# A change to a kernel

A Trainium2 kernel in Tile. Each change is traced through the code before it is run; then its result is given, and at the end why.

## The inputs

From the reference program:

~~~python
D_MODEL = 2048
BATCH = 1
SEQ = 512
DEPTH = 1
CONV_WIDTH = D_MODEL // 2
CONV_K = 3
HEAD_DIM = 128
ATTN_WIDTH = D_MODEL // 2
N_HEADS = ATTN_WIDTH // HEAD_DIM
D_FF = 4 * D_MODEL
BLOCK_Q = 128
EPS = 1e-6
SPLIT_SIZES = (CONV_WIDTH, CONV_WIDTH, CONV_WIDTH,
               ATTN_WIDTH, ATTN_WIDTH, ATTN_WIDTH,
               N_HEADS, D_MODEL, D_MODEL)
IN_COLS = sum(SPLIT_SIZES)
SPLIT_POINTS = tuple(int(v) for v in np.cumsum(SPLIT_SIZES)[:-1])
kernel_name = "hybrid_conv_fox_gated_block"
_drawn_inputs = setup_inputs
def setup_inputs(seed: int = 0) -> dict:
    key = jax.random.key(seed)
    ks = jax.random.split(key, 14)
    nrm = jax.random.normal
    x = nrm(ks[0], (BATCH, SEQ, D_MODEL), jnp.float32)
    g_mix = 1.0 + 0.02 * nrm(ks[1], (DEPTH, D_MODEL), jnp.float32)
    w_in = nrm(ks[2], (DEPTH, D_MODEL, IN_COLS), jnp.float32) * D_MODEL ** -0.5
    b_f = 2.0 + 0.5 * nrm(ks[3], (DEPTH, N_HEADS), jnp.float32)
    b_gate = 0.02 * nrm(ks[4], (DEPTH, 2 * D_MODEL), jnp.float32)
    conv_w = nrm(ks[5], (DEPTH, CONV_K, CONV_WIDTH), jnp.float32) * CONV_K ** -0.5
    w_conv_out = nrm(ks[6], (DEPTH, CONV_WIDTH, D_MODEL), jnp.float32) * CONV_WIDTH ** -0.5
    w_attn_out = nrm(ks[7], (DEPTH, ATTN_WIDTH, D_MODEL), jnp.float32) * ATTN_WIDTH ** -0.5
    w_mix_out = nrm(ks[8], (DEPTH, D_MODEL, D_MODEL), jnp.float32) * D_MODEL ** -0.5
    g_mlp = 1.0 + 0.02 * nrm(ks[9], (DEPTH, D_MODEL), jnp.float32)
    w_ff1 = nrm(ks[10], (DEPTH, D_MODEL, D_FF), jnp.float32) * D_MODEL ** -0.5
    w_ff2 = nrm(ks[11], (DEPTH, D_FF, D_MODEL), jnp.float32) * D_FF ** -0.5
    g_final = 1.0 + 0.02 * nrm(ks[12], (D_MODEL,), jnp.float32)
    return {"x": x, "g_mix": g_mix, "w_in": w_in, "b_f": b_f, "b_gate": b_gate,
            "conv_w": conv_w, "w_conv_out": w_conv_out, "w_attn_out": w_attn_out,
            "w_mix_out": w_mix_out, "g_mlp": g_mlp, "w_ff1": w_ff1, "w_ff2": w_ff2,
            "g_final": g_final}
def setup_inputs(seed=0):
    import zlib
    import numpy as np
    out = dict(_drawn_inputs(seed))
    spreads = {}
    factors = {'g_mix': 2.867, 'b_gate': 8.0, 'g_mlp': 11.716, 'g_final': 8.474}
    for name, (base, spread) in spreads.items():
        noise = np.random.default_rng([zlib.crc32(name.encode()), seed]).standard_normal(out[name].shape)
        drawn = base * np.exp(spread * noise) if base else spread * noise
        out[name] = __import__('jax').numpy.asarray(drawn.astype(out[name].dtype))
    for name, factor in factors.items():
        out[name] = (out[name] * factor).astype(out[name].dtype)
    return out
~~~

## The kernel

This version passes the check below.

~~~python
from contextlib import ExitStack
import concourse.bass as bass
import concourse.tile as tile
from concourse import mybir
from concourse._compat import with_exitstack
from concourse.masks import make_identity
F32 = mybir.dt.float32
F32R = mybir.dt.float32r
BF16 = mybir.dt.bfloat16
AF = mybir.ActivationFunctionType
ALU = mybir.AluOpType
AX = mybir.AxisListType
P = 128
S = 512
D = 2048
KT = D // P
NT = S // P
HS = S // 2
CW = D // 2
CT = CW // P
AW = D // 2
NH = AW // P
DFF = 4 * D
EPS = 1e-6
NEG = -1.0e30
COL_K, COL_Q = 3 * CW + AW, 3 * CW
COL_AV = 3 * CW + 2 * AW
COL_F = COL_AV + AW
COL_GC = COL_F + NH
COL_GA = COL_GC + D
VW = AW // 4
V1W = (AW // 2 + NH) // 2
QSCALE = float(P) ** -0.5
WBUF, SHIFT, PAD = 33 * 64, 16, 16
ORDER = ("A11", "A12", "S4", "S2", "S3", "S1", "A22")
PLACE = {"A11": 0, "A12": 1, "S4": 2, "S2": 3, "S1": 4, "S3": 5, "A22": 6}
@with_exitstack
def tile_hybrid_block(ctx: ExitStack, tc, x, g_mix, w_in, b_f, b_gate, conv_w, w_conv_out,
                      w_attn_out, w_mix_out, g_mlp, w_ff1, w_ff2, g_final, out):
    nc = tc.nc
    x, out = x[0], out[0]
    w_in, w_conv_out, w_attn_out, w_mix_out = w_in[0], w_conv_out[0], w_attn_out[0], w_mix_out[0]
    w_ff1, w_ff2 = w_ff1[0], w_ff2[0]
    const = ctx.enter_context(tc.tile_pool(name="const", bufs=1))
    stat = ctx.enter_context(tc.tile_pool(name="stat", bufs=2))
    main = ctx.enter_context(tc.tile_pool(name="main", bufs=1))
    pp = ExitStack()
    psum = pp.enter_context(tc.tile_pool(name="psum", bufs=1, space=bass.MemoryType.PSUM, reuse_waits="tile"))
    dram = ctx.enter_context(tc.tile_pool(name="dram", bufs=1, space=bass.MemoryType.DRAM))
    def phase(name):
        return tc.tile_pool(name=name, bufs=1, reuse_waits="tile")
    def bank(i, name):
        return psum.tile([P, S], F32, tag=f"p{i}", name=name)
    def pair(i, dt, name):
        return main.tile([P, 2, D], dt, tag=f"t{i}", name=name)
    def otile(shape, name, dt=F32):
        return main.tile(shape, dt, tag="o", name=name, bufs=5)
    v_d = dram.tile([NT, P, AW], F32, name="v_d")
    kq_d = dram.tile([2, NH, P, S], F32, name="kq_d")
    z_d = dram.tile([3, CT, P, S], F32, name="z_d")
    g_d = dram.tile([2, KT, P, S], F32, name="g_d")
    y_d = dram.tile([CT, P, S], F32, name="y_d")
    a_d = dram.tile([CT, P, S], F32, name="a_d")
    x1_d = dram.tile([NT, P, D], F32, name="x1_d")
    c_d = [dram.tile([P, 2, HS], F32, name=f"c_d{i}") for i in range(DFF // S)]
    s_d = [dram.tile([P, 7, 2, 4, HS], F32, name=f"s_d{i}") for i in range(DFF // 1024)]
    warm = const.tile([P, 1], F32, name="warm")
    nc.vector.memset(warm, 0.0)
    nc.scalar.activation(out=warm, in_=warm, func=AF.Square)
    ident = const.tile([P, P], F32, name="ident")
    make_identity(nc, ident)
    mhalf = const.tile([P, 1], F32, name="mhalf")
    nc.gpsimd.memset(mhalf, -0.5)
    NV = 4 * KT + 3 * CT
    cols = const.tile([P, NV], F32, name="cols")
    bf = const.tile([P, NH], F32, name="bf")
    fl = const.tile([P, NT, NH], F32, name="fl")
    gmixT, gmlpT = cols[:, 0:KT], cols[:, KT:2 * KT]
    bgT = cols[:, 2 * KT:4 * KT]
    cwT = cols[:, 4 * KT:]
    def split(src, hi, lo):
        nc.scalar.activation(out=hi, in_=src, func=AF.Copy)
        nc.vector.tensor_tensor(out=lo, in0=src, in1=hi.bitcast(F32), op=ALU.subtract)
    def sub(out, a, b):
        nc.vector.tensor_tensor(out=out, in0=a, in1=b, op=ALU.subtract)
    def add(out, a, b):
        nc.vector.tensor_tensor(out=out, in0=a, in1=b, op=ALU.add)
    def parts(shape, at=0):
        q, w = shape[1:]
        return tuple(main.tile([P, WBUF], F32R, tag=tag, name=tag, bufs=2)[:, at:at + q * w]
                     .rearrange("p (q c) -> p q c", q=q) for tag in ("th", "tl"))
    otile([P, 2, V1W], "lay")
    for i in range(4):
        main.tile([P, KT // 2, V1W], F32, tag=f"x{i}", name="lay")
    main.tile([P, PAD], F32, tag="pad", name="lay")
    parts([P, 4, S])
    for i in range(7):
        pair(i, F32, "lay")
    def mm_cols(ps, Sx, hi, lo, first):
        ps = ps[0].rearrange("p (j s) -> p j s", j=2)
        nq = hi.shape[1]
        for part in range(2):
            for q in range(nq):
                Sh, Sl = Sx(q)
                for j in range(2):
                    o, js = ps[:, j, :], slice(j * P, (j + 1) * P)
                    if part == 0:
                        nc.tensor.matmul(o, hi[:, q, js], Sh, start=first and q == 0 and j == 0, stop=False,
                                         skip_group_check=True)
                        nc.tensor.matmul(o, hi[:, q, js], Sl, start=False, stop=False, skip_group_check=True)
                    else:
                        nc.tensor.matmul(o, lo[:, q, js], Sh, start=False, stop=q == nq - 1, skip_group_check=True)
    def mm_rows(ps, Sx, hi, lo, first):
        nq, w = hi.shape[1], hi.shape[2]
        for b in range(2):
            o = ps[b][:, :w] if len(ps) == 2 else ps[0][:, b * w:(b + 1) * w]
            begin = first and (b == 0 or len(ps) == 2)
            ts = slice(b * P, (b + 1) * P)
            for part in range(2):
                for q in range(nq):
                    Sh, Sl = (e[:, ts] for e in Sx(q))
                    if part == 0:
                        nc.tensor.matmul(o, Sh, hi[:, q, :], start=begin and q == 0, stop=False, skip_group_check=True)
                        nc.tensor.matmul(o, Sl, hi[:, q, :], start=False, stop=False, skip_group_check=True)
                    else:
                        nc.tensor.matmul(o, Sh, lo[:, q, :], start=False, stop=q == nq - 1, skip_group_check=True)
    def moving(t):
        return lambda q: (t[:, 0, q, :], t[:, 1, q, :])
    free, later = [0, 1, 2, 3], []
    class Group:
        def __init__(self, view, c1, c2, w, ST, mm, banks, put, scale=1.0):
            self.view, self.cs, self.w, self.ST, self.mm, self.banks = view, (c1, c2), w, ST, mm, banks
            self.put, self.scale, self.at = put, scale, {}
        def load(self, i, j):
            t = main.tile([P, KT // 2, self.w], F32, tag=f"x{free[0]}", name=f"x{i}{j}")
            self.at[i, j] = free.pop(0)
            c = self.cs[j]
            src = self.view[:, c:c + self.w].rearrange("(q two p) c -> two p q c", two=2, p=P)
            nc.sync.dma_start(out=t, in_=src[i])
            return t
        def acc(self, which):
            return [bank(i, which) for i in self.banks["abcd".index(which)]]
        def run(self, ps, n, src, first):
            hi, lo = parts([P, KT // 2, self.w], SHIFT if self.w == HS else 0)
            split(src, hi, lo)
            self.mm(ps, self.ST(n), hi, lo, first)
        def snap(self, ps, scale=1.0):
            s = otile([P, 2, self.w], "o")
            if len(ps) == 1:
                nc.scalar.activation(out=s, in_=ps[0][:, :2 * self.w].rearrange("p (b c) -> p b c", b=2), func=AF.Copy,
                                     scale=scale)
            else:
                for b in range(2):
                    nc.scalar.activation(out=s[:, b, :], in_=ps[b][:, :self.w], func=AF.Copy, scale=scale)
            return s
        def plus(self, s, ps, scale=1.0):
            if len(ps) == 1:
                pairs = [(s, ps[0][:, :2 * self.w].rearrange("p (b c) -> p b c", b=2))]
            else:
                pairs = [(s[:, b, :], ps[b][:, :self.w]) for b in range(2)]
            for o, p in pairs:
                if scale == 1.0:
                    add(o, p, o)
                else:
                    nc.vector.scalar_tensor_tensor(out=o, in0=p, scalar=scale, in1=o, op0=ALU.mult, op1=ALU.add)
        def done(self, *ij):
            free.append(self.at.pop(ij))
        def head(self, keep=False):
            X = self.X = {}
            X[0, 0], X[1, 0] = self.load(0, 0), self.load(1, 0)
            self.a = self.acc("a")
            self.run(self.a, "A11", X[0, 0], True)
            s1 = self.snap(self.a)
            b = self.acc("b")
            self.run(b, "A12", X[1, 0], True)
            self.plus(s1, b)
            if not keep:
                self.done(0, 0)
                self.done(1, 0)
            self.put(0, 0, s1)
        def tail(self):
            if self.at:
                X = self.X
            else:
                X = {(i, 0): self.load(i, 0) for i in range(2)}
            X[0, 1], X[1, 1] = self.load(0, 1), self.load(1, 1)
            a = self.a
            c = self.acc("c")
            self.run(c, "S4", X[1, 1], True)
            while later:
                later.pop(0)()
            sub(X[0, 0], X[0, 1], X[0, 0])
            sub(X[0, 1], X[1, 1], X[0, 1])
            sub(X[1, 1], X[1, 1], X[0, 0])
            self.run(a, "S2", X[1, 1], False)
            sub(X[1, 0], X[1, 0], X[1, 1])
            self.done(1, 1)
            s2 = self.snap(a)
            d = self.acc("d")
            self.run(d, "S3", X[0, 1], True)
            self.done(0, 1)
            d1 = self.snap(d, self.scale)
            self.run(a, "S1", X[0, 0], False)
            self.done(0, 0)
            s4 = self.snap(a, self.scale)
            add(d1, d1, s4)
            self.put(1, 1, d1)
            self.plus(s4, c, self.scale)
            self.put(0, 1, s4)
            self.run(d, "A22", X[1, 0], False)
            self.done(1, 0)
            self.plus(s2, d)
            self.put(1, 0, s2)
    def eights(t, w=S):
        return tuple(t[:, e].rearrange("p (k s) -> p k s", s=w) for e in range(2))
    def wchunk(view, k0, c0, slot):
        raw = main.tile([P, 4, S], F32, tag=f"x{slot}", name="raw")
        nc.sync.dma_start(out=raw, in_=view[k0 * P:(k0 + 4) * P, c0:c0 + S].rearrange("(q p) c -> p q c", p=P))
        hi, lo = parts([P, 4, S])
        split(raw, hi, lo)
        return hi, lo
    turns = [0]
    def slot(slots):
        turns[0] += 1
        return slots[turns[0] % len(slots)]
    def gemm_t(view, kt, c0, act, banks, consume, slots=(0, 3, 2)):
        ps = [bank(i, "pt") for i in banks]
        for k0 in range(0, kt, 4):
            hi, lo = wchunk(view, k0, c0, slot(slots))
            for j in range(4):
                js = slice(j * P, (j + 1) * P)
                for q in range(4):
                    k = k0 + q
                    xh, xl = act(k)
                    nc.tensor.matmul(ps[j], hi[:, q, js], xh, start=k == 0, stop=False)
                    nc.tensor.matmul(ps[j], hi[:, q, js], xl, start=False, stop=False)
                    nc.tensor.matmul(ps[j], lo[:, q, js], xh, start=False, stop=k == kt - 1)
        for j in range(4):
            consume(j, ps[j])
    def mm3(ps, xh, xl, hi, lo, first, last):
        nc.tensor.matmul(ps, xh, hi, start=first, stop=False)
        nc.tensor.matmul(ps, xh, lo, start=False, stop=False)
        nc.tensor.matmul(ps, xl, hi, start=False, stop=last)
    def gemm_n(view, kt, c0, act, banks, consume, toks=range(NT), slots=(0, 3, 2), between={}):
        ps = {t: bank(i, "pn") for t, i in zip(toks, banks)}
        for k0 in range(0, kt, 4):
            hi, lo = wchunk(view, k0, c0, slot(slots))
            for t in toks:
                for q in range(4):
                    xh, xl = act(k0 + q, t)
                    mm3(ps[t], xh, xl, hi[:, q, :], lo[:, q, :], k0 + q == 0, k0 + q == kt - 1)
            between.get(k0 // 4, lambda: None)()
        for t in toks:
            consume(t, ps[t])
    def rstd_of(part):
        v = stat.tile([P, 1], F32, tag="v", name="v")
        nc.vector.tensor_reduce(out=v, in_=part, axis=AX.X, op=ALU.add)
        r = stat.tile([P, 1], F32, tag="r", name="r")
        nc.gpsimd.tensor_tensor(out=r, in0=v, in1=mhalf, op=ALU.pow)
        return r
    def square_part(src, part, junk):
        nc.scalar.activation(out=junk, in_=src, func=AF.Square, scale=D ** -0.5, accum_out=part)
    class Quarters:
        def __init__(self, ph, gT):
            self.gT = gT
            self.ST = {}
            for n in ("A11", "A12"):
                self.tiles(n)
            self.h1 = self.quad(pair(PLACE["S1"], F32, "h1"))
            self.h2 = self.quad(ph.tile([P, 2, D], F32, tag="h", name="h2"))
            self.H = {(0, 0): self.h1[:, 1], (1, 0): self.h1[:, 0], (0, 1): self.h2[:, 1], (1, 1): self.h2[:, 0]}
        def moving(self, n):
            return moving(self.ST[n])
        def quad(self, t):
            return t.rearrange("p e (q s) -> p e q s", q=KT // 2)
        def tiles(self, n):
            self.ST[n] = self.quad(pair(PLACE[n], F32R, n))
        def put(self, n, src, ts=slice(0, HS)):
            split(src[:, :, ts], self.ST[n][:, 0, :, ts], self.ST[n][:, 1, :, ts])
        def block(self, xt, part, t):
            r = rstd_of(part)
            i, ts = t // 2, slice(t % 2 * P, (t % 2 + 1) * P)
            dg = const.tile([P, P], F32, tag="dg", name="dg", bufs=2)
            nc.vector.tensor_scalar(out=dg, in0=ident, scalar1=r, scalar2=None, op0=ALU.mult)
            for c in range(4):
                pt = bank(6 + c % 2, "ptr")
                for k in range(4):
                    nc.tensor.matmul(pt[:, k * P:(k + 1) * P], xt[:, (4 * c + k) * P:(4 * c + k + 1) * P], dg,
                                     start=True, stop=True)
                p2 = pt.rearrange("p (q two b) -> p two q b", two=2, b=P)
                g2 = self.gT[:, 4 * c:4 * c + 4].rearrange("p (q two) -> p two q", two=2)
                for par in range(2):
                    nc.vector.tensor_tensor(out=self.H[i, par][:, 2 * c:2 * c + 2, ts], in0=p2[:, par],
                                            in1=g2[:, par].unsqueeze(2).to_broadcast([P, 2, P]), op=ALU.mult)
            if i == 0:
                self.put("A11", self.H[0, 0], ts)
                self.put("A12", self.H[0, 1], ts)
            else:
                self.put("A22", self.H[1, 1], ts)
        def sums(self):
            H = self.H
            add(H[1, 1], H[1, 0], H[1, 1])
            sub(H[1, 0], H[0, 0], H[1, 0])
            sub(H[0, 0], H[1, 1], H[0, 0])
            sub(H[0, 1], H[0, 1], H[0, 0])
            for n, h in (("S4", (0, 1)), ("S2", (0, 0)), ("S3", (1, 0)), ("S1", (1, 1))):
                self.tiles(n)
                self.put(n, H[h])
    ph = ExitStack()
    px = ph.enter_context(phase("px"))
    xin = []
    xp = [pair(2 + i, F32, "xn") for i in range(2)]
    for t in range(NT):
        h = xp[t // 2][:, t % 2]
        n = 4 if t == 0 else 2
        for i in range(n):
            nc.sync.dma_start(out=h[:, i * D // n:(i + 1) * D // n], in_=x[t * P:(t + 1) * P, i * D // n:(i + 1) * D // n])
        xin.append(h)
        if t == 0:
            rows = main.tile([NV, P], F32, tag="x3", name="rows")
            r0 = 0
            for src, n in ((g_mix[0], KT), (g_mlp[0], KT), (b_gate[0], 2 * KT)):
                nc.scalar.dma_start(out=rows[r0:r0 + n, :], in_=src.rearrange("(k p) -> k p", p=P))
                r0 += n
            nc.scalar.dma_start(out=rows[r0:r0 + 3 * CT, :], in_=conv_w[0].rearrange("j (k p) -> (j k) p", p=P))
            nc.scalar.dma_start(out=bf, in_=b_f.to_broadcast([P, NH]))
            pv = bank(7, "pv")
            nc.tensor.transpose(pv[:, :NV], rows, ident[:NV, :NV])
            nc.vector.tensor_copy(cols, pv[:, :NV])
    ss1 = const.tile([P, NT, 5], F32, name="ss1")
    nc.vector.memset(ss1[:, :, 4:5], EPS)
    Q1 = Quarters(px, gmixT)
    junk = pair(6, F32, "junk")[:, 1]
    def squares(t):
        for i in range(4):
            square_part(xin[t][:, i * S:(i + 1) * S], ss1[:, t, i:i + 1], junk[:, i * S:(i + 1) * S])
    for t in (0, 1):
        squares(t)
        Q1.block(xin[t], ss1[:, t, :], t)
    for t in (2, 3):
        squares(t)
    Q1.tiles("A22")
    for t in (2, 3):
        Q1.block(xin[t], ss1[:, t, :], t)
    def store_v(c0, w):
        def put(i, j, v):
            c = c0 + j * w
            n = min(w, AW - c)
            nc.sync.dma_start(out=v_d[2 * i:2 * i + 2, :, c:c + n].rearrange("t p c -> p t c"), in_=v[:, :, :n])
            if n < w:
                add(fl[:, 2 * i:2 * i + 2, :], v[:, :, n:], bf.unsqueeze(1).to_broadcast([P, 2, NH]))
        return put
    def store_kq(hp):
        def put(i, j, v):
            nc.sync.dma_start(out=kq_d[j, 2 * hp:2 * hp + 2, :, i * HS:(i + 1) * HS].rearrange("b p c -> p b c"), in_=v)
        return put
    cV = COL_AV + AW // 2
    gV1 = Group(w_in, cV, cV + V1W, V1W, Q1.moving, mm_rows, ((0, 1), (2, 3), (6, 7), (4, 5)), store_v(AW // 2, V1W))
    gV0 = Group(w_in, COL_AV, COL_AV + VW, VW, Q1.moving, mm_rows, ((4,), (3,), (6,), (7,)), store_v(0, VW))
    def kq(hp, banks):
        return Group(w_in, COL_K + hp * HS, COL_Q + hp * HS, HS, Q1.moving, mm_cols, banks, store_kq(hp), QSCALE)
    def steady(n):
        return ((2 + n % 2,), (3 - n % 2,), (0,), (1,))
    def whole(g):
        g.head(True)
        g.tail()
    heads = [gV0] + [kq(hp, ((a,), (3,), (6,), (7,))) for hp, a in enumerate((0, 1, 2, 5))]
    for g in heads:
        g.head()
    Q1.sums()
    ph.close()
    for g in heads:
        g.tail()
    whole(gV1)
    ph = ExitStack()
    pb = ph.enter_context(phase("pb"))
    def at(name, shape=None, dt=F32):
        return pb.tile(shape or [P, S], dt, tag="at", name=name, bufs=6)
    fa = const.tile([P, NT, NH], F32, name="fa")
    nc.scalar.activation(out=fa, in_=fl, func=AF.Abs)
    nc.scalar.activation(out=fa, in_=fa, func=AF.Exp, scale=-1.0)
    nc.scalar.activation(out=fa, in_=fa, func=AF.Ln, bias=1.0)
    lf = const.tile([P, NT, NH], F32, name="lf")
    nc.vector.tensor_scalar(out=lf, in0=fl, scalar1=0.0, scalar2=None, op0=ALU.min)
    nc.vector.tensor_tensor(out=lf, in0=lf, in1=fa, op=ALU.subtract)
    ut = at("ut")
    nc.gpsimd.memset(ut, 1.0)
    nc.gpsimd.affine_select(out=ut[:, :P], in_=ut[:, :P], compare_op=ALU.is_ge, fill=0.0, base=0,
                            pattern=[[1, P]], channel_multiplier=-1)
    pc = bank(4, "pc")
    for t in range(NT):
        nc.tensor.matmul(pc[:NH, t * P:], lf[:, t, :], ut[:, :S - t * P], start=(t == 0), stop=(t == NT - 1))
    ncT = at("ncT", [NH, S])
    nc.vector.tensor_scalar(out=ncT, in0=pc[:NH, :], scalar1=-1.0, scalar2=None, op0=ALU.mult)
    pcn = bank(5, "pcn")
    for t in range(NT):
        nc.tensor.transpose(pcn[:, t * NH:(t + 1) * NH], ncT[:, t * P:(t + 1) * P], ident[:NH, :NH])
    cn = const.tile([P, NT, NH], F32, name="cn")
    nc.vector.tensor_scalar(out=cn.rearrange("p t h -> p (t h)"), in0=pcn[:, :NT * NH], scalar1=-1.0, scalar2=None,
                            op0=ALU.mult)
    identb = const.tile([P, P], BF16, name="identb")
    nc.vector.tensor_copy(identb, ident)
    maskb = const.tile([P, P], BF16, name="maskb")
    nc.gpsimd.memset(maskb, 0.0)
    nc.gpsimd.affine_select(out=maskb, in_=maskb, compare_op=ALU.is_ge, fill=NEG, base=0,
                            pattern=[[-1, P]], channel_multiplier=1)
    cparts = pb.tile([96, S], BF16, name="cparts")
    nc.gpsimd.memset(cparts, 0.0)
    c1 = at("c1", [NH, S])
    nc.vector.tensor_copy(cparts[0:NH, :], ncT)
    nc.vector.tensor_tensor(out=c1, in0=ncT, in1=cparts[0:NH, :], op=ALU.subtract)
    nc.vector.tensor_copy(cparts[32:32 + NH, :], c1)
    c1b = at("c1b", [NH, S], BF16)
    nc.vector.tensor_copy(c1b, c1)
    c2 = at("c2", [NH, S])
    nc.vector.tensor_tensor(out=c2, in0=c1, in1=c1b, op=ALU.subtract)
    nc.vector.tensor_copy(cparts[64:64 + NH, :], c2)
    sel = pb.tile([96, NH, P], BF16, name="sel")
    nc.gpsimd.memset(sel, 0.0)
    for b in range(3):
        nc.vector.tensor_copy(sel[32 * b:32 * b + NH, :, :],
                              identb[0:NH, 0:NH].unsqueeze(2).to_broadcast([NH, NH, P]))
    mt = [0]
    def m1(name):
        mt[0] += 1
        return bank(4 + mt[0] % 4, name)
    def attend(h):
        kT, qT = at("kT"), at("qT")
        nc.sync.dma_start(out=kT, in_=kq_d[0, h])
        nc.sync.dma_start(out=qT, in_=kq_d[1, h])
        vv = at("vv", [P, NT, P])
        nc.sync.dma_start(out=vv, in_=v_d[:, :, h * P:(h + 1) * P].rearrange("t p c -> p t c"))
        o = bank(4, "o")
        for qi in range(NT):
            n = (qi + 1) * P
            qs = slice(qi * P, n)
            sc = bank(5 + 2 * (qi % 2), "sc")
            nc.tensor.matmul(sc[:, :n], qT[:, qs], kT[:, :n], start=True, stop=False)
            nc.tensor.matmul(sc[:, :n], sel[:, h, :], cparts[:, :n], start=False, stop=False)
            nc.tensor.matmul(sc[:, qs], identb, maskb, start=False, stop=True)
            nm = stat.tile([P, 1], F32, tag="nm", name="nm")
            nc.vector.tensor_reduce(out=nm, in_=sc[:, :n], axis=AX.X, op=ALU.max, negate=True)
            bias = stat.tile([P, 1], F32, tag="bias", name="bias")
            nc.vector.scalar_tensor_tensor(out=bias, in0=nm, scalar=cn[:, qi, h:h + 1], in1=cn[:, qi, h:h + 1],
                                           op0=ALU.subtract, op1=ALU.add)
            p = at("p")
            sm = stat.tile([P, 1], F32, tag="sm", name="sm")
            nc.scalar.activation(out=p[:, :n], in_=sc[:, :n], func=AF.Exp, bias=bias, accum_out=sm)
            rs = stat.tile([P, 1], F32, tag="rs", name="rs")
            nc.vector.reciprocal(out=rs, in_=sm)
            nc.vector.tensor_scalar(out=p[:, :n], in0=p[:, :n], scalar1=rs, scalar2=None, op0=ALU.mult)
            tp = bank(6, "tp")
            for ki in range(qi + 1):
                nc.tensor.transpose(tp[:, ki * P:(ki + 1) * P], p[:, ki * P:(ki + 1) * P], ident)
            pt = at("pt")
            nc.vector.tensor_copy(pt[:, :n], tp[:, :n])
            for ki in range(qi + 1):
                nc.tensor.matmul(o[:, qs], vv[:, ki, :], pt[:, ki * P:(ki + 1) * P], start=(ki == 0), stop=(ki == qi))
        ov = at("ov")
        nc.scalar.activation(out=ov, in_=o, func=AF.Copy)
        nc.sync.dma_start(out=a_d[h], in_=ov)
    def conv_job(f):
        cv, cc, cb = at("cv"), at("cc"), at("cb")
        for k, t in enumerate((cb, cc, cv)):
            nc.sync.dma_start(out=t, in_=z_d[k, f])
        u = at("u", [P, S + 2])
        nc.gpsimd.memset(u[:, 0:2], 0.0)
        nc.vector.tensor_tensor(out=u[:, 2:], in0=cv, in1=cc, op=ALU.mult)
        w = [cwT[:, i * CT + f:i * CT + f + 1] for i in range(3)]
        y = at("y")
        nc.vector.tensor_scalar(out=y, in0=u[:, 0:S], scalar1=w[0], scalar2=None, op0=ALU.mult)
        for i in (1, 2):
            nc.vector.scalar_tensor_tensor(out=y, in0=u[:, i:S + i], scalar=w[i], in1=y, op0=ALU.mult, op1=ALU.add)
        nc.vector.tensor_tensor(out=y, in0=cb, in1=y, op=ALU.mult)
        nc.sync.dma_start(out=y_d[f], in_=y)
    n = 0
    for g in (4, 2, 0, 5, 3, 1):
        def put_z(i, j, v, g=g):
            f = 4 * (g % 2) + 2 * j
            nc.sync.dma_start(out=z_d[g // 2, f:f + 2, :, i * HS:(i + 1) * HS].rearrange("b p c -> p b c"), in_=v)
        if n < NH // 2:
            for h in (2 * n, 2 * n + 1):
                attend(h)
        whole(Group(w_in, g * S, g * S + HS, HS, Q1.moving, mm_cols, steady(n), put_z))
        n += 1
    for f in range(CT):
        conv_job(f)
    for f in range(0, KT, 2):
        def put_g(i, j, v, f=f):
            for b in range(2):
                k = j * KT + f + b
                nc.scalar.activation(out=v[:, b, :], in_=v[:, b, :], func=AF.Sigmoid, bias=bgT[:, k:k + 1])
            nc.sync.dma_start(out=g_d[j, f:f + 2, :, i * HS:(i + 1) * HS].rearrange("b p c -> p b c"), in_=v)
        whole(Group(w_in, COL_GC + f * P, COL_GA + f * P, HS, Q1.moving, mm_cols, steady(n), put_g))
        n += 1
    def split_from(src, tags):
        r = []
        for i in range(2):
            hi, lo = eights(pair(tags[i], F32R, "act"))
            for k in range(4):
                raw = at("raw")
                nc.sync.dma_start(out=raw, in_=src[4 * i + k])
                split(raw, hi[:, k, :], lo[:, k, :])
            r.append((hi, lo))
        return lambda k: tuple(e[:, k % 4, :] for e in r[k // 4])
    yact = split_from(y_d, (0, 1))
    aact = split_from(a_d, (2, 3))
    ph.close()
    ph = ExitStack()
    pc_ = ph.enter_context(phase("pc"))
    M = {}
    M[0, 0], M[0, 1], M[1, 0] = (eights(pair(i, F32R, "m"), HS) for i in (4, 5, 6))
    M[1, 1] = eights(pc_.tile([P, 2, D], F32R, tag="h", name="m"), HS)
    for c in range(4):
        held = main.tile([P, 4, S], F32, tag="x1", name="held")
        def gate(k, j, c=c):
            t = otile([P, S], "gt")
            nc.sync.dma_start(out=t, in_=g_d[k, 4 * c + j])
            return t
        def cons_cv(j, ps, held=held, gate=gate):
            g = gate(0, j)
            nc.vector.tensor_tensor(out=held[:, j, :], in0=ps, in1=g, op=ALU.mult)
        def cons_at(j, ps, held=held, gate=gate, c=c):
            g = gate(1, j)
            nc.vector.tensor_tensor(out=g, in0=ps, in1=g, op=ALU.mult)
            add(g, g, held[:, j, :])
            k = 4 * c + j
            for p in range(2):
                hi, lo = M[p, k // 8]
                split(g[:, p * HS:(p + 1) * HS], hi[:, k % 8, :], lo[:, k % 8, :])
        gemm_t(w_conv_out, CT, c * S, yact, range(4), cons_cv)
        gemm_t(w_attn_out, CT, c * S, aact, range(4, 8), cons_at)
    ss2 = const.tile([P, NT, 5], F32, name="ss2")
    nc.vector.memset(ss2[:, :, 4:5], EPS)
    def rows_block(*at):
        t = main.tile([P, 2, 2, S], F32, tag="x1", name="x1")
        for e, (i, c) in enumerate(at):
            nc.gpsimd.dma_start(out=t[:, e], in_=x[i * HS:(i + 1) * HS, c * S:(c + 1) * S].rearrange(
                "(t p) c -> p t c", p=P))
            X1[i, c] = t[:, e]
    def mact(k, t):
        hi, lo = M[t // 2, k // 8]
        ts = slice(t % 2 * P, (t % 2 + 1) * P)
        return hi[:, k % 8, ts], lo[:, k % 8, ts]
    def add_into(c):
        def f(t, ps):
            xs = X1[t // 2, c][:, t % 2, :]
            add(xs, ps, xs)
            square_part(xs, ss2[:, t, c:c + 1], ps)
            if t % 2:
                i = t // 2
                nc.gpsimd.dma_start(out=x1_d[2 * i:2 * i + 2, :, c * S:(c + 1) * S].rearrange("t p c -> p t c"),
                                    in_=X1[i, c])
        return f
    class Blocks:
        def __init__(self):
            self.T, self.at, self.F = {}, {}, {}
            for c in (0, 1):
                self.piece(2 * c, [(n, c) for n in ("A11", "A12", "A22", "S1")])
                self.piece(2 * c + 1, [("S2", c), ("S4", c), ("S3", c), ("A22", c + 2)])
        def piece(self, k, names):
            t = main.tile([P, 4, 2, 2, HS], F32R, tag=f"t{k}", name="ST")
            self.T[k] = t
            for e, name in enumerate(names):
                self.at[name] = (k, e)
        def moving(self, n):
            def f(q):
                k, e = self.at[n, q // 2]
                return self.T[k][:, e, 0, q % 2, :], self.T[k][:, e, 1, q % 2, :]
            return f
        def put(self, name, c, src):
            k, e = self.at[name, c]
            split(src, self.T[k][:, e, 0], self.T[k][:, e, 1])
        def turn(self, i, c, banks=(6, 7)):
            self.F[i, c] = [bank(b, "ptr").rearrange("p (two s) -> p two s", two=2) for b in banks]
            for q, pt in enumerate(self.F[i, c]):
                for par in range(2):
                    k = 2 * q + par
                    for t in range(2):
                        nc.tensor.transpose(pt[:, par, t * P:(t + 1) * P], X1[i, c][:, t, k * P:(k + 1) * P], ident)
        def gained(self, i, c):
            up, down = otile([P, 2, HS], "up"), otile([P, 2, HS], "down")
            for q, pt in enumerate(self.F[i, c]):
                for par, o in enumerate((up, down)):
                    k = 4 * c + 2 * q + par
                    nc.scalar.activation(out=o[:, q, :], in_=pt[:, par, :], func=AF.Copy, scale=gmlpT[:, k:k + 1])
            self.F[i, c] = up, down
        def split_banks(self, c):
            for par, name in enumerate(("A11", "A12")):
                k, e = self.at[name, c]
                for q, pt in enumerate(self.F[0, c]):
                    hi, lo = (self.T[k][:, e, h, q, :] for h in range(2))
                    g = gmlpT[:, 4 * c + 2 * q + par:4 * c + 2 * q + par + 1]
                    nc.scalar.activation(out=hi, in_=pt[:, par, :], func=AF.Copy, scale=g)
                    nc.vector.scalar_tensor_tensor(out=lo, in0=pt[:, par, :], scalar=g, in1=hi.bitcast(F32), op0=ALU.mult,
                                                   op1=ALU.subtract)
        def split_first(self, c):
            self.put("A11", c, self.F[0, c][0])
            self.put("A12", c, self.F[0, c][1])
        def sums(self, c):
            (a11, a12), (a21, a22) = self.F[0, c], self.F[1, c]
            self.put("A22", c, a22)
            add(a22, a21, a22)
            self.put("S1", c, a22)
            sub(a21, a11, a21)
            self.put("S3", c, a21)
            sub(a11, a22, a11)
            self.put("S2", c, a11)
            sub(a12, a12, a11)
            self.put("S4", c, a12)
    X1 = {}
    rows_block((0, 0), (1, 0))
    gemm_n(w_mix_out, KT, 0, mact, range(4), add_into(0))
    rows_block((0, 1), (1, 1))
    Q2 = Blocks()
    def first(c):
        Q2.turn(0, c)
        Q2.gained(0, c)
        Q2.split_first(c)
    def second(c):
        Q2.turn(1, c)
        Q2.gained(1, c)
    gemm_n(w_mix_out, KT, S, mact, (4, 5, 0, 1), add_into(1), between={0: lambda: first(0), 1: lambda: second(0),
                                                                       2: lambda: Q2.sums(0)})
    rows_block((0, 2), (0, 3))
    gemm_n(w_mix_out, KT, 2 * S, mact, (2, 3), add_into(2), (0, 1),
           between={0: lambda: first(1), 1: lambda: second(1), 2: lambda: Q2.sums(1)})
    def first2():
        Q2.turn(0, 2)
        Q2.gained(0, 2)
    gemm_n(w_mix_out, KT, 3 * S, mact, (4, 5), add_into(3), (0, 1), between={0: first2})
    Q2.piece(4, [("A11", 2), ("A12", 2), ("A11", 3), ("A12", 3)])
    Q2.piece(5, [(n, 2) for n in ("S2", "S4", "S3", "S1")])
    def first3():
        Q2.turn(0, 3, (4, 5))
        rows_block((1, 2), (1, 3))
    gemm_n(w_mix_out, KT, 2 * S, mact, (0, 1), add_into(2), (2, 3),
           between={0: first3, 1: lambda: Q2.split_first(2), 2: lambda: Q2.split_banks(3)})
    def sums2():
        Q2.sums(2)
        Q2.gained(0, 3)
    gemm_n(w_mix_out, KT, 3 * S, mact, (2, 3), add_into(3), (2, 3), between={0: lambda: second(2), 1: sums2})
    Q2.piece(6, [(n, 3) for n in ("S2", "S4", "S3", "S1")])
    second(3)
    def factors():
        ms, r = (const.tile([P, NT], F32, name=n) for n in ("ms", "r4"))
        nc.vector.tensor_reduce(out=ms, in_=ss2, axis=AX.X, op=ALU.add)
        nc.gpsimd.tensor_tensor(out=r, in0=ms, in1=mhalf.to_broadcast([P, NT]), op=ALU.pow)
        ones = const.tile([P, P], F32, tag="dg", name="ones", bufs=2)
        nc.vector.memset(ones, 1.0 / S)
        pt = bank(6, "mean")
        nc.tensor.matmul(pt[:, :NT], ones, ms, start=True, stop=True)
        mean, common, back = (const.tile([P, 1], F32, name=n) for n in ("mean", "common", "back"))
        nc.vector.tensor_reduce(out=mean, in_=pt[:, :NT], axis=AX.X, op=ALU.add)
        nc.gpsimd.tensor_tensor(out=common, in0=mean, in1=mhalf, op=ALU.pow)
        nc.vector.reciprocal(out=back, in_=common)
        nc.vector.tensor_scalar(out=r, in0=r, scalar1=back, scalar2=None, op0=ALU.mult)
        nc.vector.tensor_tensor(out=r, in0=r, in1=r, op=ALU.mult)
        return common, r
    def put_u(g):
        quarters = {}
        def square(v, out):
            nc.scalar.activation(out=out, in_=v, func=AF.Square)
        def sums(j):
            r = pf.tile([P, 7, HS], F32, tag="r", name="r")
            if j == 0:
                nc.gpsimd.dma_start(out=r[:, 0:6:5], in_=c_d[g])
            else:
                square(quarters[0, j], r[:, 0:6:5])
            low = quarters[1, j]
            square(low[:, 1, :], r[:, 3, :])
            square(low[:, 0, :], low[:, 0, :])
            add(r[:, 4, :], low[:, 0, :], r[:, 3, :])
            sub(r[:, 1, :], r[:, 0, :], low[:, 0, :])
            sub(r[:, 2, :], r[:, 4, :], r[:, 0, :])
            sub(r[:, 6, :], r[:, 5, :], r[:, 2, :])
            h = pf.tile([P, 7, HS], F32R, tag="rh", name="rh")
            nc.scalar.activation(out=h, in_=r, func=AF.Copy)
            nc.vector.tensor_tensor(out=r, in0=r, in1=h.bitcast(F32), op=ALU.subtract)
            q = 2 * (g % 2) + j
            nc.gpsimd.dma_start(out=s_d[g // 2][:, :, 0, q, :], in_=h.bitcast(F32))
            nc.gpsimd.dma_start(out=s_d[g // 2][:, :, 1, q, :], in_=r)
        def put(i, j, v):
            nc.scalar.activation(out=v, in_=v, func=AF.Relu, scale=common)
            if (i, j) == (0, 0):
                square(v, v)
                nc.gpsimd.dma_start(out=c_d[g], in_=v)
                return
            quarters[i, j] = v
            if j == 0:
                later.append(lambda: sums(0))
            elif len(quarters) == 2:
                sums(1)
        return put
    def ff1(g, banks):
        return Group(w_ff1, g * S, g * S + HS, HS, Q2.moving, mm_cols, banks, put_u(g))
    ph.close()
    ph = ExitStack()
    pf = ph.enter_context(phase("pf"))
    n = turns[0] + 1
    free[:] = [(0, 3, 2)[(n + i) % 3] for i in range(3)] + [1]
    heads = [ff1(g, ((4 + g,), (0,), (1,), (7,))) for g in range(2)]
    common, turned = factors()
    heads[0].head(True)
    Q2.sums(3)
    heads[1].head()
    for g in heads:
        g.tail()
    US = ((4, ("A11", "S3")), (5, ("S2", "A22")), (6, ("S1", "A12")), (2, ("S4",)))
    def load_sums(seg, ks, ST):
        for k in ks:
            place, names = US[k]
            t = main.tile([P, 2, 2, 4, HS], F32R, tag=f"t{place}", name="us")
            nc.gpsimd.dma_start(out=t[:, :len(names)].bitcast(F32), in_=s_d[seg][:, 2 * k:2 * k + len(names)])
            for e, n in enumerate(names):
                ST[n] = moving(t[:, e])
    for g in range(2, DFF // S):
        group = ff1(g, ((2 + 2 * (g % 2),), (3,), (1,), (7,)))
        group.head(True)
        if g == DFF // S - 1:
            us0 = {}
            load_sums(0, (0,), us0)
        group.tail()
    load_sums(0, (1, 2, 3), us0)
    later.pop()()
    ph.close()
    pp.close()
    ph = ExitStack()
    pg = ph.enter_context(phase("pg"))
    pairs = ph.enter_context(tc.tile_pool(name="pairs", bufs=1, space=bass.MemoryType.PSUM, reuse_waits="tile"))
    xp = [pair(i, F32, "x1") for i in (0, 1)]
    x1 = [xp[t // 2][:, t % 2] for t in range(NT)]
    ss3 = const.tile([P, NT, 5], F32, name="ss3")
    nc.vector.memset(ss3[:, :, 4:5], EPS)
    NSEG, NW = DFF // 1024, 1024
    def finish(i, j, cg, ps):
        c = 2 * cg + j
        for e in range(2):
            t = 2 * i + e
            xs = x1[t][:, c * S:(c + 1) * S]
            nc.vector.scalar_tensor_tensor(out=xs, in0=ps[:, e], scalar=turned[:, t:t + 1], in1=xs, op0=ALU.mult, op1=ALU.add)
            square_part(xs, ss3[:, t, c:c + 1], otile([P, S], "junk"))
            if (i, c) != (0, 3):
                nc.vector.tensor_tensor(out=xs, in0=xs, in1=gf[:, c * S:(c + 1) * S], op=ALU.mult)
    def residual(i, j, cg):
        c = 2 * cg + j
        old = pg.tile([P, 2, S], F32, tag="old", name="old", bufs=2)
        nc.gpsimd.dma_start(out=old, in_=x1_d[2 * i:2 * i + 2, :, c * S:(c + 1) * S].rearrange("t p c -> p t c"))
        for e in range(2):
            t = 2 * i + e
            xs = x1[t][:, c * S:(c + 1) * S]
            nc.vector.scalar_tensor_tensor(out=xs, in0=xs, scalar=turned[:, t:t + 1], in1=old[:, e], op0=ALU.mult,
                                           op1=ALU.add)
    def banks2(i, name):
        return pairs.tile([P, 2, S], F32, tag=f"q{i}", name=name)
    def unit(seg, cg, ST):
        a, d = banks2(cg, "a"), banks2(1 - cg, "d")
        if seg == 0:
            kept[cg] = banks2(2 + cg, "b")
        b = kept[cg]
        X, at = {}, {}
        for i, j in ((0, 0), (0, 1), (1, 1), (1, 0)):
            at[i, j] = free.pop(0)
            t = main.tile([P, 4, S], F32, tag=f"x{at[i, j]}", name=f"y{i}{j}")
            c = NW * cg + S * j
            src = w_ff2[seg * 1024:(seg + 1) * 1024, c:c + S].rearrange("(q two p) c -> two p q c", two=2, p=P)
            nc.sync.dma_start(out=t, in_=src[i])
            X[i, j] = t
        def run(ps, n, src, first):
            hi, lo = parts([P, 4, S])
            split(src, hi, lo)
            mm_rows((ps[:, 0], ps[:, 1]), ST[n], hi, lo, first)
        last = seg == NSEG - 1
        begun = set()
        def into(i, j, ps, end=False):
            c = NW * cg + S * j
            xs = xp[i][:, :, c:c + S]
            if last and end:
                finish(i, j, cg, ps)
            elif seg == 0 and (i, j) not in begun:
                nc.scalar.activation(out=xs, in_=ps, func=AF.Copy)
            else:
                add(xs, ps, xs)
            begun.add((i, j))
        run(a, "A11", X[0, 0], True)
        sub(X[0, 0], X[0, 1], X[0, 0])
        sub(X[0, 1], X[1, 1], X[0, 1])
        into(0, 0, a)
        run(d, "S3", X[0, 1], True)
        free.append(at[0, 1])
        t2 = main.tile([P, 4, S], F32, tag="t3", name="t2")
        sub(t2, X[1, 1], X[0, 0])
        into(1, 1, d)
        run(a, "S2", t2, False)
        sub(t2, X[1, 0], t2)
        into(1, 0, a)
        if last:
            residual(1, 0, cg)
        run(d, "A22", t2, False)
        into(1, 0, d, True)
        if last:
            residual(1, 1, cg)
        run(a, "S1", X[0, 0], False)
        free.append(at[0, 0])
        into(1, 1, a, True)
        if last:
            residual(0, 0, cg)
        run(b, "A12", X[1, 0], seg == 0)
        free.append(at[1, 0])
        if last:
            into(0, 0, b, True)
            residual(0, 1, cg)
        run(a, "S4", X[1, 1], False)
        free.append(at[1, 1])
        into(0, 1, a, True)
    kept = {}
    for seg in range(NSEG):
        ST = us0
        if seg > 0:
            ST = {}
            load_sums(seg, range(4), ST)
        if seg == 1:
            gf = pg.tile([P, D], F32, tag="h", name="gf")
            nc.gpsimd.dma_start(out=gf, in_=g_final.partition_broadcast(P))
        for cg in range(2):
            unit(seg, cg, ST)
    for t in (2, 3, 0, 1):
        r = rstd_of(ss3[:, t, :])
        rows_t = slice(t * P, (t + 1) * P)
        xt = x1[t]
        nc.scalar.activation(out=xt[:, 0:S], in_=xt[:, 0:S], func=AF.Copy, scale=r)
        nc.sync.dma_start(out=out[rows_t, 0:S], in_=xt[:, 0:S])
        if t < 2:
            nc.vector.scalar_tensor_tensor(out=xt[:, 3 * S:], in0=xt[:, 3 * S:], scalar=r, in1=gf[:, 3 * S:],
                                           op0=ALU.mult, op1=ALU.mult)
        else:
            nc.vector.tensor_scalar(out=xt[:, 3 * S:], in0=xt[:, 3 * S:], scalar1=r, scalar2=None, op0=ALU.mult)
        nc.scalar.activation(out=xt[:, S:2 * S], in_=xt[:, S:2 * S], func=AF.Copy, scale=r)
        nc.scalar.dma_start(out=out[rows_t, S:2 * S], in_=xt[:, S:2 * S])
        nc.vector.tensor_scalar(out=xt[:, 2 * S:3 * S], in0=xt[:, 2 * S:3 * S], scalar1=r, scalar2=None, op0=ALU.mult)
        nc.sync.dma_start(out=out[rows_t, 2 * S:], in_=xt[:, 2 * S:])
    ph.close()
_INS = ['x', 'g_mix', 'w_in', 'b_f', 'b_gate', 'conv_w', 'w_conv_out', 'w_attn_out', 'w_mix_out', 'g_mlp',
        'w_ff1', 'w_ff2', 'g_final']
_OUTS = [((1, 512, 2048), 'float32')]
def kernel(**inputs):
    import numpy as _np
    import concourse.bacc as _bacc
    import concourse.tile as _tile
    from concourse import mybir as _mybir
    from concourse.bass_utils import run_bass_kernel_spmd as _run
    nc = _bacc.Bacc("TRN2", target_bir_lowering=False, num_devices=1)
    arrays, args = {}, []
    for name in _INS:
        a = _np.ascontiguousarray(inputs[name])
        arrays[f"in_{name}_dram"] = a
        args.append(nc.dram_tensor(f"in_{name}_dram", a.shape, _mybir.dt.from_np(a.dtype), kind="ExternalInput").ap())
    for i, (shape, dtype) in enumerate(_OUTS):
        dt = _mybir.dt.from_np(_np.dtype(dtype))
        args.append(nc.dram_tensor(f"out_{i}_dram", shape, dt, kind="ExternalOutput").ap())
    with _tile.TileContext(nc) as tc:
        tile_hybrid_block(tc, *args)
    r = _run(nc, [arrays], core_ids=[0])
    got = tuple(r.results[0][f"out_{i}_dram"] for i in range(len(_OUTS)))
    return got[0]
~~~

## The check

Each version is built for the chip and then run in the instruction-level simulator with its race detector on. The run must end, and the outputs must be finite and agree with the reference within bounds. A version can fail by a data race, a semaphore race, a deadlock, NaN or inf, wrong values, a read of memory that it has not written, or a refusal by the build. The simulator fills memory that was never written with NaN and refuses most reads of bytes that still belong to an earlier tile. Tile gives a tile its slot at its first write; tiles of one tag take their slots in the order in which the code first writes them, while other ready work may be reordered; a deadlock over slots is found when the kernel is built.

## Change 1, to the kernel above

~~~diff
--- before.py
+++ after.py
@@ -165,12 +165,13 @@
                     nc.vector.scalar_tensor_tensor(out=o, in0=p, scalar=scale, in1=o, op0=ALU.mult, op1=ALU.add)
         def done(self, *ij):
             free.append(self.at.pop(ij))
-        def head(self, keep=False):
+        def head(self, keep=False, between=lambda: None):
             X = self.X = {}
             X[0, 0], X[1, 0] = self.load(0, 0), self.load(1, 0)
             self.a = self.acc("a")
             self.run(self.a, "A11", X[0, 0], True)
             s1 = self.snap(self.a)
+            between()
             b = self.acc("b")
             self.run(b, "A12", X[1, 0], True)
             self.plus(s1, b)
@@ -641,22 +642,20 @@
         Q2.gained(0, 3)
     gemm_n(w_mix_out, KT, 3 * S, mact, (2, 3), add_into(3), (2, 3), between={0: lambda: second(2), 1: sums2})
     Q2.piece(6, [(n, 3) for n in ("S2", "S4", "S3", "S1")])
-    second(3)
-    def factors():
-        ms, r = (const.tile([P, NT], F32, name=n) for n in ("ms", "r4"))
+    def factors(common, r):
+        ms = const.tile([P, NT], F32, name="ms")
         nc.vector.tensor_reduce(out=ms, in_=ss2, axis=AX.X, op=ALU.add)
         nc.gpsimd.tensor_tensor(out=r, in0=ms, in1=mhalf.to_broadcast([P, NT]), op=ALU.pow)
         ones = const.tile([P, P], F32, tag="dg", name="ones", bufs=2)
         nc.vector.memset(ones, 1.0 / S)
         pt = bank(6, "mean")
         nc.tensor.matmul(pt[:, :NT], ones, ms, start=True, stop=True)
-        mean, common, back = (const.tile([P, 1], F32, name=n) for n in ("mean", "common", "back"))
+        mean, back = (const.tile([P, 1], F32, name=n) for n in ("mean", "back"))
         nc.vector.tensor_reduce(out=mean, in_=pt[:, :NT], axis=AX.X, op=ALU.add)
         nc.gpsimd.tensor_tensor(out=common, in0=mean, in1=mhalf, op=ALU.pow)
         nc.vector.reciprocal(out=back, in_=common)
         nc.vector.tensor_scalar(out=r, in0=r, scalar1=back, scalar2=None, op0=ALU.mult)
         nc.vector.tensor_tensor(out=r, in0=r, in1=r, op=ALU.mult)
-        return common, r
     def put_u(g):
         quarters = {}
         def square(v, out):
@@ -700,8 +699,11 @@
     n = turns[0] + 1
     free[:] = [(0, 3, 2)[(n + i) % 3] for i in range(3)] + [1]
     heads = [ff1(g, ((4 + g,), (0,), (1,), (7,))) for g in range(2)]
-    common, turned = factors()
-    heads[0].head(True)
+    common, turned = (const.tile([P, n], F32, name="factors") for n in (1, NT))
+    def rest():
+        second(3)
+        factors(common, turned)
+    heads[0].head(True, rest)
     Q2.sums(3)
     heads[1].head()
     for g in heads:
~~~

### Trace

1. The hunks in order.
   - `head` gains `between=lambda: None` and calls `between()` after `s1 = self.snap(self.a)`. This touches tag `o` and the position of later PSUM banks.
   - The early `second(3)` is removed. It used banks 6 and 7, two `o` tiles and reads of `X1[1, 3]`.
   - `factors` takes `common, r` as arguments, makes only `ms`, `mean` and `back`, and returns nothing.
   - `common, turned = (const.tile([P, n], F32, name="factors") for n in (1, NT))` makes both tiles in pool `const`, which has `bufs=1`.
   - `rest` calls `second(3)` and then `factors(common, turned)`. It is passed to `heads[0].head(True, rest)`.

2. `head` with the default. Does any other caller change? `g.head()` and `g.head(True)` get a lambda that does nothing, so the gV0, kq, gV1, z, g and later ff1 groups emit the same instructions. This closes at once.

3. Does the A11 product of `heads[0]` read stationary data that `second(3)` or `Q2.sums(3)` would have supplied? `Q2.moving("A11")` reads pieces (A11, c) for q//2 = c = 0..3.
   - c=0 and c=1 are written by `first(0)` and `first(1)` through `split_first`.
   - c=2 is written by `Q2.split_first(2)`, and c=3 by `Q2.split_banks(3)`.
   - All come before `heads[0].head`. A12 is written by the same calls.

   `second(3)` writes only `F[1, 3]`, whose first consumer is `Q2.sums(3)`, still after `heads[0].head`. The data order holds.

4. Does slot `x1` get overwritten before the delayed `turn(1, 3)` reads `X1[1, 3]`? `free` is a permutation of 0, 3, 2 followed by 1. `heads[0].head(True, rest)` takes the first two entries and keeps them; `heads[1].head()` takes the third and then 1. So tag `x1` is next written by `heads[1]`'s second load, after `rest` has been traced. The write waits for the release of the row block, whose transposes are already in the code. No cycle arises.

5. Tag `o`, five buffers. `gained(0, 3)` in `sums2` leaves two tiles live. `s1` is a third, and `gained(1, 3)` adds two, making five. The old order had the same five, with `s1` last. `s1` needs `common` in `put(0, 0, s1)`, traced after `rest`, and `rest` needs no sixth `o` tile. `Q2.sums(3)` then frees four before `heads[1]`'s snap. That count fits exactly.

6. PSUM. `heads[0]` uses bank 4 for a and bank 0 for b. `turn(1, 3)` uses 6 and 7, and "mean" then uses tag `p6` after `gained` has read it out. Bank 4 earlier held half of `F[0, 3]`, which `sums2` drained through `gained(0, 3)`. The a accumulator is kept until the tail and nothing in `rest` touches bank 4. No overlap appears.

7. Python scoping. The generator's `n` is its own, so the outer `n` is untouched. `put_u` closes over `common` of the enclosing function, assigned before `put` is first called in `heads[0].head`. Shapes are [128, 1] and [128, 4], as the old ones were.

8. The two factor tiles. Do `common` and `turned` have separate slots? Both calls carry `name="factors"` and no `tag`. In Tile the default tag is the tile's name, tiles of one tag share `bufs` slots, and the slot is sized to the larger. The passing code fits this reading: the removed lines used one generator expression with `name=n` over "mean", "common" and "back", with "common" live together with each of the other two under `bufs=1`, so separation came from the names and not from the call site. Here the names are equal, so `common` and `turned` have one tag and one slot of 32 bytes per partition.

9. Which of the two takes the slot? Slots are given at the first write. Inside `factors`, `nc.gpsimd.tensor_tensor(out=r, in0=ms, ...)` comes first, with `r` being `turned`. It takes the only slot of "factors". Next is `nc.gpsimd.tensor_tensor(out=common, in0=mean, in1=mhalf, op=ALU.pow)`, the first write of `common`. It needs that slot, so it must wait for the release of `turned`, which depends on all of `turned`'s accessors.

10. Can those accessors finish? They include `nc.vector.tensor_scalar(out=r, in0=r, scalar1=back, ...)`. `back` comes from `nc.vector.reciprocal(out=back, in_=common)`, which needs `common` written. So `common` waits for the release of `turned`, the release waits for the multiply by `back`, the multiply waits for `back`, and `back` waits for `common`. `turned` is also read in `finish` and `residual`, at the far end of the kernel behind every `put` that uses `scale=common`. Reordering of ready work does not help, since first writes of one tag keep code order. Even the other order would stick, because `common` is read by every ff1 `put` and `turned` is needed only later but is first written inside `factors`, ahead of those puts in the code.

11. Could it show instead as a race or as overwritten values? Tile gives the slot to `common` only after the release, so the two never hold the bytes together. The build meets the stuck allocation before anything runs. The operands themselves are legal: both pow operations are on SBUF tiles on GpSimd, as before.

12. Weighing. The moved `second(3)`, the banks, the `x1` slot and the five `o` buffers close. The shared name in a one-buffer pool closes a cycle on every schedule, through `common`, `back` and `turned`. The forecast is a slot deadlock found at the build.

Verdict before the run: it deadlocks (chance of passing: 4 in 100).

### Result

The version deadlocked.

~~~text
DeadlockException: Deadlock detected!
Tile factors_11631 (needed by I-11718, InstTensorTensor from kernel.py::655) is waiting for a slot of tag 'factors' (without tag= or offset=, a tile's tag is its name) of pool 'const' (bufs=1); all of that tag's slots are held by factors_11632.
Tile o_12334 (needed by I-12335, InstActivation from kernel.py::150) is waiting for a slot of tag 'o' (without tag= or offset=, a tile's tag is its name) of pool 'main' (bufs=5); all of that tag's slots are held by o_11690, o_11850, o_12022, o_12077, o_12131.
Tile th_12521 (needed by I-12523, InstActivation from kernel.py::82) is waiting for a slot of tag 'th' (without tag= or offset=, a tile's tag is its name) of pool 'main' (bufs=2); all of that tag's slots are held by th_12391, th_12462.
Tile x10_12942 (needed by I-12943, InstDMACopy from kernel.py::139) is waiting for a slot of tag 'x1' of pool 'main' (bufs=1); all of that tag's slots are held by x01_12632.
Tile x01_13056 (needed by I-13057, InstDMACopy from kernel.py::139) is waiting for a slot of tag 'x0' of pool 'main' (bufs=1); all of that tag's slots are held by x00_12516.
Tile x11_13058 (needed by I-13059, InstDMACopy from kernel.py::139) is waiting for a slot of tag 'x2' of pool 'main' (bufs=1); all of that tag's slots are held by x10_12518.
Tile x00_12940 (needed by I-12941, InstDMACopy from kernel.py::139) is waiting for a slot of tag 'x3' of pool 'main' (bufs=1); all of that tag's slots are held by x11_12634.
If the tiles on a line above must be live at the same time, raise bufs= for their tag or give some of them another tag.
  line 863, in kernel: with _tile.TileContext(nc) as tc:
~~~

## Trying a fix

Steps 8 to 10 found this fault. `factors_11631` is `common`, waiting at I-11718 (`kernel.py::655`) in `const` (bufs=1); `factors_11632` is `turned`, the holder. The lines for `o`, `th` and `x0` to `x3` follow downstream. Each factor tile needs its own name.

~~~diff
--- before.py
+++ after.py
@@ -700,5 +700,5 @@
     free[:] = [(0, 3, 2)[(n + i) % 3] for i in range(3)] + [1]
     heads = [ff1(g, ((4 + g,), (0,), (1,), (7,))) for g in range(2)]
-    common, turned = (const.tile([P, n], F32, name="factors") for n in (1, NT))
+    common, turned = (const.tile([P, w], F32, name=name) for name, w in (("common", 1), ("r4", NT)))
     def rest():
         second(3)
~~~

With names "common" and "r4", each tile has its own slot, so the pow that writes `common` waits only for `mean`. The names clash with no other tile in `const`, and the space is that of the passing kernel. The remaining risk is a hidden second fault: tag `o` reaches exactly five live tiles while `rest` runs, but `s1` then completes and `Q2.sums(3)` frees the others. A pass is likely. Chance of passing: 94 in 100.

The patched version passed the check.

The run confirms that two names remove the deadlock and that no second fault was behind it; the patched version was not run on a chip. The patch cures the fault for the check, adds no order and gives up no part of the change: `rest` and `between` stay. The forecast's "waits only for `mean`" is inexact, since the pow also reads `mhalf`, written long before. No other printed line needs mending.

## Why change 1 failed

The deciding rule is the one the message states: without `tag=` or `offset=`, a tile's tag is its name, and the tiles of one tag share that tag's `bufs` slots. Before the change, `name=n` ran over distinct strings, so tiles made by one expression still had slots of their own.

On a chip. The build stops while the instructions are being ordered, so no program exists and nothing reaches a chip.

The trace in hindsight. Steps 8 to 10 decided it. Two remarks are wrong, though neither bears on the verdict. Step 10 says that even the other order would stick, but with `common` first the write of `turned` would only wait for the accesses of `common`, and neither the reciprocal nor the Relu in `put_u` needs `turned`, so no cycle of data follows. Step 1 says that `factors` makes only `ms`, `mean` and `back`, but it also still makes `ones` under tag `dg`. Step 8 inferred the default tag from the old distinct names; the message now states that rule. Step 5's count of five `o` tiles agrees with the code. The patched version keeps `rest` and `between` and passed, so the moved `second(3)`, the banks 6 and 7, the slot `x1` and the `o` buffers are settled together as harmless for the check.

To carry over. When tiles are made in a comprehension or generator without a tag, check which of them share a name, since that name is their tag, and give a name or a tag of its own, or enough `bufs`, to those that must be live together. In a pool with `bufs=1`, two live tiles of one name, made without `tag=`, `offset=` or a `bufs=` of their own, share one slot, and if the first cannot finish without the second the build deadlocks.
